# A change to a kernel

A Trainium2 kernel in Tile. Each change is traced through the code before it is run; then its result is given, and at the end why.

## The inputs

From the reference program:

~~~python
D_MODEL = 1024
BATCH = 1
SEQ = 256
DEPTH = 1
D_MIX = D_MODEL
HEAD_DIM = 64
NSA_HEADS = 8
NSA_KV_HEADS = 2
NSA_WIDTH = NSA_HEADS * HEAD_DIM
KV_W = NSA_KV_HEADS * HEAD_DIM
CONV_GROUPS = 8
CONV_WIDTH = D_MIX - NSA_WIDTH
CONV_K = 3
CMP_BLK = 32
CMP_STRIDE = 16
SEL_BLK = 64
SEL_TOPN = 8
WINDOW = 512
Q_BLK = 64
FORCE_SCORE = 1e4
REL_BUCKETS = 32
REL_MAX_DIST = 128
PEER_HEADS = 8
PEER_NKEYS = 128
PEER_EXPERTS = PEER_NKEYS * PEER_NKEYS
PEER_QDIM = 128
PEER_TOPK = 16
PEER_CHUNK = 128
EPS = 1e-6
IN_SIZES = (NSA_WIDTH, KV_W, KV_W, KV_W, KV_W, KV_W, KV_W, NSA_HEADS * 3,
            CONV_WIDTH, CONV_WIDTH, CONV_WIDTH)
IN_COLS = sum(IN_SIZES)
SPLIT_POINTS = tuple(int(v) for v in np.cumsum(IN_SIZES)[:-1])
ATT_HEADS = 8
ATT_HEAD_DIM = 128
ATT_WIDTH = ATT_HEADS * ATT_HEAD_DIM
MOBA_BLOCK = 256
MOBA_TOPK = 3
Q_CHUNK = 128
ROPE_THETA = 500000.0
ROPE_DIM = ATT_HEAD_DIM // 4
GDN_HEADS = 8
GDN_KDIM = 128
GDN_VDIM = 128
GDN_KWIDTH = GDN_HEADS * GDN_KDIM
def setup_inputs(seed=0):
    out = dict(first_inputs(seed))
    for name, value in second_inputs(seed + 1).items():
        if name != "x":
            out[name + "_2"] = value
    return out
def setup_inputs(seed=0):
    import zlib
    import numpy as np
    out = dict(_drawn_inputs(seed))
    spreads = {}
    factors = {'ln_ffn_g': 2.837, 'cmp_pe_k': 8.0, 'norm_attn_g': 3.153, 'norm_conv_g': 3.226}
    for name, (base, spread) in spreads.items():
        noise = np.random.default_rng([zlib.crc32(name.encode()), seed]).standard_normal(out[name].shape)
        drawn = base * np.exp(spread * noise) if base else spread * noise
        out[name] = __import__('jax').numpy.asarray(drawn.astype(out[name].dtype))
    for name, factor in factors.items():
        out[name] = (out[name] * factor).astype(out[name].dtype)
    return out
~~~

## The kernel

This version passes the check below. Parts that the changes do not touch are left out, as marked.

~~~python
import numpy as np
from contextlib import ExitStack
import concourse.bass as bass
import concourse.tile as tile
from concourse import mybir
from concourse._compat import with_exitstack
F32 = mybir.dt.float32
F32R = mybir.dt.float32r
F16 = mybir.dt.float16
I32 = mybir.dt.int32
U32 = mybir.dt.uint32
AF = mybir.ActivationFunctionType
ALU = mybir.AluOpType
AX = mybir.AxisListType
PSUM = bass.MemoryType.PSUM
EPS = 1e-6
NEG = -1e30
class Loads:
    def __init__(self, eng, pool, order, ahead, tag):
        self.eng, self.pool, self.order, self.n, self.tag = eng, pool, order, ahead, tag
        self.loaded = self.used = 0
        self.cap = len(order)
        self.t = {}
    def fill(self):
        while self.loaded < min(self.used + self.n, self.cap):
            t = self.pool.tile([128, 1024], F32, tag=self.tag, name=self.tag)
            self.eng.dma_start(t, self.order[self.loaded])
            self.t[self.loaded] = t
            self.loaded += 1
    def next(self):
        self.fill()
        t = self.t.pop(self.used)
        self.used += 1
        return t
class Splits:
    def __init__(self, nc, loads, pool, ahead):
        self.nc, self.loads, self.pool, self.n = nc, loads, pool, ahead
        self.eng = nc.vector
        self.cut = self.used = 0
        self.hl = {}
        self.part = None
        self.alt = {}
    def upper(self, n=3):
        if self.part is None and self.cut < min(self.used + n, len(self.loads.order)):
            t = self.loads.next()
            h, l = self.alt[self.cut]() if self.cut in self.alt else [self.pool.tile([128, 1024], F32R, tag=n, name=n) for n in ("wh", "wl")]
            self.nc.scalar.copy(h, t)
            self.part = t, h, l
    def fill(self, n=None):
        n = self.n if n is None else n
        while self.cut < min(self.used + n, len(self.loads.order)):
            self.upper(n)
            t, h, l = self.part
            self.eng.tensor_tensor(l, t, h.bitcast(F32), op=ALU.subtract)
            self.hl[self.cut] = (h, l)
            self.cut += 1
            self.part = None
            self.loads.fill()
    def take(self, n):
        self.fill(n)
        r = [self.hl.pop(self.used + i) for i in range(n)]
        self.used += n
        return r
    def next(self):
        self.fill(1)
        r = self.hl.pop(self.used)
        self.used += 1
        self.fill()
        return r
class Robin:
    def __init__(self, width):
        self.active, self.queue, self.width = [], [], width
    def add(self, gen):
        self.queue.append(gen)
    def step(self):
        if self.queue and len(self.active) < self.width:
            self.active.append(self.queue.pop(0))
        for g in list(self.active):
            try:
                next(g)
            except StopIteration:
                self.active.remove(g)
        return bool(self.active or self.queue)
    def drain(self):
        while self.step():
            pass
def split3(nc, out, pairs, mid=None):
    n = len(pairs)
    for i, ((wh, wl), (xh, xl)) in enumerate(pairs):
        if mid is not None:
            mid(i)
        nc.tensor.matmul(out, lhsT=wh, rhs=xh, start=(i == 0), stop=False)
        nc.tensor.matmul(out, lhsT=wh, rhs=xl, start=False, stop=False)
        nc.tensor.matmul(out, lhsT=wl, rhs=xh, start=False, stop=(i == n - 1))
@with_exitstack
def tile_block(ctx, tc, a, VEC, out):
    nc = tc.nc
    V, S, P, T = nc.vector, nc.scalar, nc.gpsimd, nc.tensor
    ctx.enter_context(tc.manual_schedule())
    const = ctx.enter_context(tc.tile_pool(reuse_waits="tile", name="const", bufs=1))
    raw = ctx.enter_context(tc.tile_pool(reuse_waits="tile", name="raw", bufs=4))
    spl = ctx.enter_context(tc.tile_pool(reuse_waits="tile", name="spl", bufs=3))
    act = ctx.enter_context(tc.tile_pool(reuse_waits="tile", name="act", bufs=1))
    mmp = ctx.enter_context(tc.tile_pool(reuse_waits="tile", name="mmp", bufs=2, space=PSUM))
    xT = act.tile([128, 8, 256], F32, name="xT")
    vec = const.tile([128, a["vec"].shape[1]], F32, name="vec")
    blobs = {"vec": vec}
    def vc(name, i=0, n=None):
        b, o, w = VEC[name]
        return blobs[b][:, o + i:o + i + (w - i if n is None else n)]
    cn = vc
    ones = const.tile([128, 128], F32, name="ones")
    epst = const.tile([128, 1], F32, name="epst")
    V.memset(ones, 1.0)
    V.memset(epst, EPS)
    hH = act.tile([128, 8, 256], F32R, name="hH")
    hL = act.tile([128, 8, 256], F32R, name="hL")
    modT = const.tile([128, 48], F32, name="modT")
# ... lines 119 to 121 left out
    nsa = ph1.enter_context(tc.tile_pool(reuse_waits="tile", name="nsa", bufs=1))
    n2 = ph1.enter_context(tc.tile_pool(reuse_waits="tile", name="n2", bufs=2))
    mp = ExitStack()
    modp = mp.enter_context(tc.tile_pool(reuse_waits="tile", name="modp", bufs=1))
    modr = mp.enter_context(tc.tile_pool(reuse_waits="tile", name="modr", bufs=8))
    crow = modp.tile([1, 1024], F32, name="crow")
# ... lines 128 to 136 left out
    cb_ = modp.tile([128, 1024], F32, name="cb_")
    def warm(ps, n):
        for _ in range(n):
            T.matmul(ps[:, 0:128], lhsT=ones, rhs=ones, start=True, stop=True)
    for i in range(2):
        ps = mmp.tile([128, 512], F32, tag="mm", name="cps_")
# ... lines 143 to 145 left out
    def col_sums(ps, sq, first, last):
        for tt in range(2):
            T.matmul(ps[:, tt:tt + 1], lhsT=sq[:, 128 * tt:128 * tt + 128], rhs=ones[:, 0:1], start=first and tt == 0, stop=last,
                     skip_group_check=True)
    def spread(out, r, dg):
        for tt in range(2):
            V.tensor_scalar(dg[:, tt], cn("ident"), r[:, tt:tt + 1], None, op0=ALU.mult)
        T.matmul(out, lhsT=ones, rhs=dg.rearrange("p t k -> p (t k)"), start=True, stop=True)
    def rstd(ps, n, out):
        r = n2.tile([128, 2], F32, tag="rcol", name="rcol")
        S.activation(r, ps, AF.Sqrt, bias=epst, scale=1.0 / n)
        V.reciprocal(r, r)
        spread(out, r, n2.tile([128, 2, 128], F32, tag="rs", name="dg", bufs=1))
    def mod_col():
        if m1.used == 48:
            return
        u = ordr[m1.used]
        t = m1.next()
        V.tensor_tensor_reduce(t, t, cb_, 1.0, 0.0, ALU.mult, ALU.add, modT[:, u:u + 1])
        m1.fill()
    kall = nsa.tile([128, 528], F32, name="kall")
    zc = nsa.tile([128, 4, 258], F32, name="zc")
    vrep = nsa.tile([16, 128], F32, name="vrep")
    for t in (kall, zc, vrep):
        V.memset(t, 0.0)
    pooled = []
    def pool_mod():
        u = ordr[m1.used]
        m1.n = 0
        t = m1.next()
        P.tensor_tensor(t, t, cb_, op=ALU.mult)
        pooled.append((t, u))
    def sum_mod():
        t, u = pooled.pop(0)
        S.activation(t, t, AF.Copy, accum_out=modT[:, u:u + 1])
        m1.n = 8 - len(pooled)
        m1.fill()
    A1 = const.tile([128, 8], F32, name="A1")
    A2 = const.tile([128, 8], F32, name="A2")
    b1p = const.tile([128, 8], F32, name="b1p")
    sq = nsa.tile([128, 8, 256], F32, tag="sq", name="sq")
    xr = nsa.tile([128, 8, 256], F32, tag="xr", name="xr")
    nsav = nsa.tile([128, a["nsav"].shape[1]], F32, name="nsav")
    blobs["nsav"] = nsav
    cw1 = nsa.tile([128, 2, 16, 64], F32, tag="cw1", name="cw1")
    bias = nsa.tile([128, 8, 256], F32, name="bias")
    S.activation(sq, xT, AF.Square)
    V.tensor_scalar(b1p, vc("bmod", 8, 8), 1.0, None, op0=ALU.add)
    ps = mmp.tile([128, 256], F32, tag="mm", name="ss")
    warm(ps, 6)
    for k in range(8):
        col_sums(ps, sq[:, k], k == 0, k == 7)
    def spare():
        t = nsa.tile([128, 2, 1024], F32R, tag="cw1", name="wx")
        return t[:, 0], t[:, 1]
    ws.alt[2] = spare
    w1.n = 0
    ws.eng = P
    ws.fill(2)
    ws.eng = V
    ws.fill(3)
    mod_col()
    mod_col()
    pb = mmp.tile([128, 256], F32, tag="mm", name="rbc")
    rs = n2.tile([128, 256], F32, tag="aff2", name="rs", bufs=1)
    rstd(ps[:, 0:2], 1024, pb)
    S.copy(rs, pb)
    for k in range(2):
        P.tensor_tensor(xr[:, k], xT[:, k], rs, op=ALU.mult)
    for k in range(8):
        while m1.used < 2 * k + 2:
            mod_col()
        V.tensor_scalar(A1[:, k:k + 1], modT[:, 8 + k:9 + k], b1p[:, k:k + 1], vc("lnmix", k, 1), op0=ALU.add, op1=ALU.mult)
        V.tensor_tensor(modT[:, k:k + 1], modT[:, k:k + 1], vc("bmod", k, 1), op=ALU.add)
        t = n2.tile([128, 256], F32, tag="aff", name="aff")
        S.activation(t, xr[:, k], AF.Identity, bias=modT[:, k:k + 1], scale=A1[:, k:k + 1])
        S.copy(hH[:, k], t)
        (V if k == 7 else P).tensor_tensor(hL[:, k], t, hH[:, k].bitcast(F32), op=ALU.subtract)
        if k < 6:
            P.tensor_tensor(xr[:, k + 2], xT[:, k + 2], rs, op=ALU.mult)
    w1.n = 4
    w1.fill()
    hooks, marks = [], {3, 7}
    def half_way(i):
        if i in marks:
            for f in hooks:
                f()
    def unit_T(parts=None, ps=None):
        H, L = ws.next()
        ps = mmp.tile([128, 256], F32, tag="mm", name="pj") if ps is None else ps
        split3(nc, ps, [((H[:, 128 * k:128 * k + 128], L[:, 128 * k:128 * k + 128]), x) for k, x in enumerate(parts or h_parts)], half_way)
        return ps
    def units_T(outs, parts, between=None, order=None):
        hl = ws.take(len(outs))
        for k in order or range(8):
            xh, xl = parts[k]
            if between is not None:
                between(k)
            for ps, (H, L) in zip(outs, hl):
                wh, wl = H[:, 128 * k:128 * k + 128], L[:, 128 * k:128 * k + 128]
                T.matmul(ps, lhsT=wh, rhs=xh, start=(k == (order or [0])[0]), stop=False)
                T.matmul(ps, lhsT=wh, rhs=xl, start=False, stop=False)
                T.matmul(ps, lhsT=wl, rhs=xh, start=False, stop=(k == (order or [7])[-1]))
        ws.fill(1)
    h_parts = [(hH[:, k], hL[:, k]) for k in range(8)]
    kcT = nsa.tile([128, 2, 256], F32, name="kcT")
    qT = nsa.tile([128, 4, 256], F32, name="qT")
    vN = nsa.tile([128, 2, 256], F32, name="vN")
    gT = nsa.tile([24, 256], F32, name="gT")
    gN = nsa.tile([128, 2, 24], F32, name="gN")
    oc = nsa.tile([128, 4, 256], F32, name="oc")
    oa = nsa.tile([128, 4, 256], F32, name="oa")
    sqcm = nsa.tile([128, 8, 256], F32, tag="sq", name="sqcm")
    sqc, sqm = sqcm[:, 0:4], sqcm[:, 4:8]
    px = ph1.enter_context(tc.tile_pool(reuse_waits="tile", name="px", bufs=2, space=PSUM))
    def proj():
        o2 = [mmp.tile([128, 256], F32, tag="mm", name="pj") for _ in range(2)] + [px.tile([128, 256], F32, tag="o", name="pj")]
        scr = px.tile([128, 128], F32, tag="t", name="scr")
        units_T(o2, h_parts, lambda k: warm(scr, 12 if k == 0 else 5 if k > 1 else 0))
        for i in range(2):
            S.copy(kcT[:, i], o2[i])
        yield
        S.activation(gT, o2[2][0:24], AF.Tanh, scale=0.5)
        yield
        for m in range(4):
            S.activation(qT[:, m], unit_T(), AF.Copy, scale=0.125)
            if m == 2:
                for tt in range(2):
                    pt = px.tile([128, 24], F32, tag="s1", name="pg", bufs=1)
                    T.transpose(pt, gT[:, 128 * tt:128 * tt + 128], cn("ident")[0:24, 0:24])
                    V.tensor_scalar(gN[:, tt], pt, 0.5, 0.5, op0=ALU.mult, op1=ALU.add)
            yield
        for i in range(2):
            S.copy(kall[:, 256 * i:256 * i + 256], unit_T())
            yield
        ps = [px.tile([128, 256], F32, tag=t, name="pv", bufs=1) for t in ("s1", "s0")]
        for u in range(2):
            H, L = ws.next()
            for tt in range(2):
                s = slice(128 * tt, 128 * tt + 128)
                for kk in range(4):
                    k = 4 * u + kk
                    cs = slice(256 * kk, 256 * kk + 256)
                    T.matmul(ps[tt], lhsT=hH[:, k, s], rhs=H[:, cs], start=(k == 0), stop=False)
                    T.matmul(ps[tt], lhsT=hH[:, k, s], rhs=L[:, cs], start=False, stop=False)
                    T.matmul(ps[tt], lhsT=hL[:, k, s], rhs=H[:, cs], start=False, stop=(k == 7))
                half_way(3 + 4 * tt)
            if u == 1:
                for tt in range(2):
                    S.copy(vN[:, tt], ps[tt])
            yield
        for i in range(4):
            ccs = n2.tile([128, 256], F32, tag="cc", name="cc")
            S.copy(ccs, unit_T())
            yield
            V.tensor_tensor(zc[:, i, 2:258], unit_T(), ccs, op=ALU.mult)
            yield
            y = n2.tile([128, 256], F32, tag="y", name="y")
            w = lambda j: vc("convw", 3 * i + j, 1)
            V.tensor_scalar(y, zc[:, i, 2:258], w(2), None, op0=ALU.mult)
            V.scalar_tensor_tensor(y, zc[:, i, 1:257], w(1), y, ALU.mult, ALU.add)
            V.scalar_tensor_tensor(y, zc[:, i, 0:256], w(0), y, ALU.mult, ALU.add)
            V.tensor_tensor(oc[:, i], unit_T(), y, op=ALU.mult)
            yield
            S.activation(sqc[:, i], oc[:, i], AF.Square)
    kcmp = kall[:, 512:528]
    PcT = nsa.tile([128, 2, 128], F32, name="PcT")
    Vbd = nsa.tile([128, 4, 128], F32, name="Vbd")
    def compress():
        for i, (w2, pen) in enumerate((("wk2", "pek"), ("wv2", "pev"))):
            blk = n2.tile([128, 2, 16, 15], F32, tag="blk", name="blk")
            for g in range(2):
                src = kcT[64 * g:64 * g + 64, i]
                for u in range(2):
                    win = bass.AP(tensor=src.tensor, offset=src.offset + u, ap=[src.ap[0], [2, 16], [16, 15]])
                    pe = vc(pen)[64 * g:64 * g + 64, u:32:2]
                    V.tensor_tensor(blk[64 * u:64 * u + 64, g], win, pe.unsqueeze(2).to_broadcast([64, 16, 15]), op=ALU.add)
                yield
            ps = px.tile([64, 2, 16], F32, tag="t", name="cps")
            for j in range(16):
                T.matmul(ps[:, :, 0:15], lhsT=cw1[:, i, j], rhs=blk[:, :, j], start=(j == 0), stop=(j == 15))
            yield
            gl = n2.tile([128, 16], F32, tag="gl", name="gl")
            for g in range(2):
                S.activation(gl[64 * g:64 * g + 64, 0:15], ps[:, g, 0:15], AF.Gelu_apprx_tanh)
            yield
            if i == 0:
                p2 = px.tile([128, 16], F32, tag="t", name="cp2")
                T.matmul(p2[:, 0:15], lhsT=vc(w2), rhs=gl[:, 0:15], start=True, stop=True)
                yield
                V.tensor_copy(kcmp[:, 0:15], p2[:, 0:15])
            else:
                p2 = px.tile([16, 128], F32, tag="t", name="cp3")
                T.matmul(p2[0:15], lhsT=gl[:, 0:15], rhs=vc(w2), start=True, stop=True)
                yield
                V.tensor_copy(vrep[0:15], p2[0:15])
                p3 = px.tile([128, 128], F32, tag="t", name="cp4")
                T.matmul(p3, lhsT=cn("rep")[0:16], rhs=vrep, start=True, stop=True)
                yield
                V.tensor_tensor(Vbd, cn("hm").rearrange("p (m c) -> p m c", m=4), p3.unsqueeze(1).to_broadcast([128, 4, 128]), op=ALU.mult)
    def cmp_attn():
        while units[0] < 6:
            yield
        for tt in range(2):
            ps = [px.tile([128, 4, 16], F32, tag="t", name="sc") for _ in range(2)]
            for h in range(8):
                p0 = 64 * (h // 4)
                T.matmul(ps[h // 4][:, h % 4], lhsT=qT[p0:p0 + 64, h % 4, 128 * tt:128 * tt + 128], rhs=kcmp[p0:p0 + 64],
                         start=True, stop=True)
            if tt == 0:
                start_heads()
            yield
            e = n2.tile([128, 8, 16], F32, tag="ce", name="ce")
            m = n2.tile([128, 8, 1], F32, tag="cm", name="cm")
            for g in range(2):
                V.tensor_tensor(e[:, 4 * g:4 * g + 4], ps[g], vc("cbias", 128 * tt + 64 * g, 64).rearrange("p (h n) -> p h n", h=4), op=ALU.add)
            V.tensor_reduce(m, e, axis=AX.X, op=ALU.max)
            V.tensor_tensor(e, e, m.to_broadcast([128, 8, 16]), op=ALU.subtract)
            S.activation(e, e, AF.Exp)
            yield
            V.tensor_reduce(m, e, axis=AX.X, op=ALU.add)
            V.reciprocal(m, m)
            V.scalar_tensor_tensor(m, gN[:, tt].rearrange("p (h b) -> p h b", b=3)[:, :, 0:1], cn("rowm")[:, tt:tt + 1], m, ALU.mult, ALU.mult)
            V.tensor_tensor(e, e, m.to_broadcast([128, 8, 16]), op=ALU.mult)
            pt = px.tile([128, 128], F32, tag="o", name="ct")
            T.transpose(pt, e.rearrange("p h n -> p (h n)"), cn("ident"))
            yield
            S.copy(PcT[:, tt], pt)
    ops = {}
    def head(h):
        m, g = h % 4, h // 4
        p0 = 64 * g
        while units[0] < 8:
            yield
        s1 = px.tile([128, 512], F32, tag="s1", name="s1", bufs=1)
        s0 = px.tile([128, 256], F32, tag="s0", name="s0", bufs=1)
        ks = kall[p0:p0 + 64, 0:512]
        T.matmul(s1, lhsT=qT[p0:p0 + 64, m, 128:256], rhs=ks, start=True, stop=True)
        T.matmul(s0, lhsT=qT[p0:p0 + 64, m, 0:128], rhs=ks.rearrange("p (b k) -> p b k", b=2)[:, :, 0:128], start=True, stop=True)
        yield
        e1 = n2.tile([128, 2, 256], F32, tag="e1", name="e1")
        e0 = n2.tile([128, 2, 128], F32, tag="e0", name="e0")
        mx = n2.tile([128, 4], F32, tag="mx", name="mx")
        sm = n2.tile([128, 4], F32, tag="sm", name="sm")
        for b in range(2):
            V.tensor_tensor_reduce(e0[:, b], s0[:, 128 * b:128 * b + 128], bias[:, h, 128:256], 1.0, NEG, ALU.add, ALU.max, mx[:, b:b + 1])
            V.tensor_tensor_reduce(e1[:, b], s1[:, 256 * b:256 * b + 256], bias[:, h], 1.0, NEG, ALU.add, ALU.max, mx[:, 2 + b:3 + b])
        V.tensor_scalar(mx, mx, -1.0, None, op0=ALU.mult)
        marked["scores"] += 1
        yield
        for b in range(2):
            S.activation(e0[:, b], e0[:, b], AF.Exp, bias=mx[:, b:b + 1], accum_out=sm[:, b:b + 1])
            S.activation(e1[:, b], e1[:, b], AF.Exp, bias=mx[:, 2 + b:3 + b], accum_out=sm[:, 2 + b:3 + b])
        yield
        V.reciprocal(sm, sm)
        V.tensor_tensor(sm.rearrange("p (t b) -> p t b", t=2), sm.rearrange("p (t b) -> p t b", t=2), gN[:, :, 3 * h + 1:3 * h + 3], op=ALU.mult)
        for b in range(2):
            V.tensor_scalar(e0[:, b], e0[:, b], sm[:, b:b + 1], None, op0=ALU.mult)
            V.tensor_scalar(e1[:, b], e1[:, b], sm[:, 2 + b:3 + b], None, op0=ALU.mult)
        yield
        t0 = px.tile([128, 2, 256], F32, tag="t", name="t0")
        t1 = px.tile([128, 2, 128], F32, tag="t", name="t1")
        for b in range(2):
            T.transpose(t0[:, b, 0:128], e0[:, b], cn("ident"))
            T.transpose(t0[:, b, 128:256], e1[:, b, 0:128], cn("ident"))
            T.transpose(t1[:, b], e1[:, b, 128:256], cn("ident"))
        yield
        p0t = n2.tile([128, 2, 256], F32, tag="p0", name="p0t")
        p1t = n2.tile([128, 2, 128], F32, tag="p1", name="p1t")
        S.copy(p0t, t0)
        V.tensor_copy(p1t, t1)
        marked["copies"] += 1
        yield
        if g == 0:
            ops[m] = px.tile([128, 256], F32, tag="o", name="ops")
            T.matmul(ops[m], lhsT=Vbd[:, m], rhs=PcT.rearrange("p t k -> p (t k)"), start=True, stop=False, skip_group_check=True)
        o = ops[m]
        for b in range(2):
            vs = lambda kt: vN[:, kt, 128 * b + 64 * g:128 * b + 64 * g + 64]
            last = (b == 1 and g == 1)
            T.matmul(o[p0:p0 + 64], lhsT=vs(0), rhs=p0t[:, b], start=False, stop=False, skip_group_check=True)
            T.matmul(o[p0:p0 + 64, 128:256], lhsT=vs(1), rhs=p1t[:, b], start=False, stop=last, skip_group_check=True)
        yield
        if g == 1:
            S.copy(oa[:, m], ops.pop(m))
            S.activation(sqm[:, m], oa[:, m], AF.Square)
    marked = {"scores": 0, "copies": 0, "heads": 0}
    mix = {}
    def counted(g):
        yield from g
        marked["heads"] += 1
    def norm_conv():
        while marked["scores"] < 8:
            yield
        ps = px.tile([128, 256], F32, tag="s0", name="ss", bufs=1)
        for i in range(4):
            col_sums(ps, sqc[:, i], i == 0, i == 3)
        yield
        while marked["copies"] < 8:
            yield
        S.activation(dum, epst, AF.Sqrt)
        ssa[0] = px.tile([128, 256], F32, tag="o", name="ssa")
        for i in range(3):
            col_sums(ssa[0], sqm[:, i], i == 0, False)
        r = px.tile([128, 256], F32, tag="s1", name="rc", bufs=1)
        rstd(ps[:, 0:2], 512, r)
        sum_mod()
        sum_mod()
        yield
        yield from halves(oc, 4, r, [(hH[:, k], hL[:, k]) for k in range(4, 8)])
    def halves(src, k0, r, hl):
        last = None
        for k in range(5):
            if k < 4:
                t = n2.tile([128, 256], F32, tag="aff", name="aff")
                V.scalar_tensor_tensor(t, src[:, k], vc("nmix", k0 + k, 1), r, ALU.mult, ALU.mult)
                S.copy(hl[k][0], t)
            if last is not None:
                V.tensor_tensor(hl[k - 1][1], last, hl[k - 1][0].bitcast(F32), op=ALU.subtract)
            last = t
            yield
    ssa = [None]
    dum = const.tile([128, 1], F32, name="dum")
    rr = Robin(1)
    def start_heads():
        marks.clear()
        marks.update((3, 7))
        rr.width = 3
        for m in range(4):
            rr.add(counted(head(m)))
            rr.add(counted(head(m + 4)))
    def beside():
        rr.step()
        units[1] += 1
        if units[0] > 9 and m1.used < 34 and (units[1] % 2 == 0 or units[0] < 14):
            mod_col()
    units = [0, 0]
    hooks.append(beside)
    for _ in proj():
        units[0] += 1
        n = units[0]
        if n == 1:
            nc.sync.dma_start(nsav, a["nsav"])
            for i in range(2):
                nc.sync.dma_start(cw1[:, i], a["cw1"][i])
            nc.sync.dma_start(bias, a["rbias"])
        if n == 4:
            marks.clear()
            marks.update((3, 7))
            rr.add(compress())
            rr.add(cmp_attn())
        if n == 5:
            m1.cap = 48
            m1.fill()
        if n == 8:
            ws.eng = P
    rr.active.append(norm_conv())
    ws.fill(3)
    for _ in range(6):
        pool_mod()
    while marked["heads"] < 8:
        rr.step()
    rr.drain()
    hooks.clear()
    ahl = nsa.tile([128, 2, 4, 256], F32R, tag="xr", name="ahl")
    col_sums(ssa[0], sqm[:, 3], False, True)
    ra = px.tile([128, 256], F32, tag="s0", name="ra", bufs=1)
    rstd(ssa[0][:, 0:2], 512, ra)
    sum_mod()
    sum_mod()
    parts = [(ahl[:, 0, k], ahl[:, 1, k]) for k in range(4)]
    for _ in halves(oa, 0, ra, parts):
        pass
    parts += [(hH[:, k], hL[:, k]) for k in range(4, 8)]
    ws.alt[ws.used + 3] = spare
    sq2 = nsa.tile([128, 8, 256], F32, tag="sq", name="sq2")
    banks = [(mmp, "mm", None), (mmp, "mm", None), (px, "s1", 1), (px, "t", None), (px, "t", None)]
    def bank(k):
        p, tag, b = banks[k % 5]
        return p.tile([128, 256], F32, tag=tag, name="pj", **({"bufs": b} if b else {}))
    o8 = [bank(k) for k in range(3)]
    units_T(o8, parts, None, [4, 5, 6, 7, 0, 1, 2, 3])
    ss2 = px.tile([128, 256], F32, tag="o", name="ss2")
    sum_mod()
    sum_mod()
    for k in range(8):
        if 3 <= k + 2 < 8:
            o8.append(unit_T(parts, bank(k + 2)))
        V.tensor_tensor(modT[:, 16 + k:17 + k], modT[:, 16 + k:17 + k], vc("bmod", 16 + k, 1), op=ALU.add)
        V.scalar_tensor_tensor(xT[:, k], o8[k], modT[:, 16 + k:17 + k], xT[:, k], ALU.mult, ALU.add)
        S.activation(sq2[:, k], xT[:, k], AF.Square)
        if k > 1:
            col_sums(ss2, sq2[:, k - 2], k == 2, False)
        while m1.used < min(36 + 2 * k, 48):
            mod_col()
    col_sums(ss2, sq2[:, 6], False, False)
    V.tensor_tensor(modT[:, 24:48], modT[:, 24:48], vc("bmod", 24, 24), op=ALU.add)
    V.scalar_tensor_tensor(A2, modT[:, 32:40], 1.0, vc("lnffn"), ALU.add, ALU.mult)
    col_sums(ss2, sq2[:, 7], False, True)
    rs2 = px.tile([128, 256], F32, tag="s0", name="rs2", bufs=1)
    rstd(ss2[:, 0:2], 1024, rs2)
    warm(px.tile([128, 128], F32, tag="o", name="scr"), 0)
    prev = None
    for k in range(9):
        if k < 8:
            t = n2.tile([128, 256], F32, tag="aff", name="aff")
            V.scalar_tensor_tensor(t, xT[:, k], A2[:, k:k + 1], rs2, ALU.mult, ALU.mult)
            S.activation(hH[:, k], t, AF.Identity, bias=modT[:, 24 + k:25 + k])
        if prev is not None:
            V.scalar_tensor_tensor(hL[:, k - 1], prev, modT[:, 23 + k:24 + k], hH[:, k - 1].bitcast(F32), ALU.add, ALU.subtract)
        prev = t
    q2 = [mmp.tile([128, 256], F32, tag="mm", name="pj") for _ in range(2)]
    units_T(q2, h_parts)
    mp.close()
    ph1.close()
    NK = 128
    NA = 29
    HALF = 64
    GS = 1024.0
    NA_SEG = [16 // (i + 1) for i in range(8)]
    SEG = [sum(NA_SEG[:i]) for i in range(9)]
    NC = SEG[8] + 8
    pe_ = ExitStack()
    ou = ExitStack()
    pk_p = pe_.enter_context(tc.tile_pool(reuse_waits="tile", name="pk_p", bufs=1))
    actp = pe_.enter_context(tc.tile_pool(reuse_waits="tile", name="actp", bufs=NA + 1))
    dsp = ctx.enter_context(tc.tile_pool(name="dsp", bufs=1, space=bass.MemoryType.DRAM))
    dact = dsp.tile([HALF - NA, 128, 256], F32, name="dact")
    wp = pe_.enter_context(tc.tile_pool(reuse_waits="tile", name="wp", bufs=2))
    gps = pe_.enter_context(tc.tile_pool(reuse_waits="tile", name="gps", bufs=2, space=PSUM))
    G = pk_p.tile([128, HALF, 256], F32, name="G")
    iT = pk_p.tile([128, 2, 256], F16, name="iT")
    gB = pk_p.tile([128, 2, 256], F16, name="gB")
    iota2 = pk_p.tile([128, 128, 2], F16, name="iota2")
    V.tensor_copy(iota2, cn("iota").unsqueeze(2).to_broadcast([128, 128, 2]))
    ro = ExitStack()
    rp1 = ro.enter_context(tc.tile_pool(reuse_waits="tile", name="rp1", bufs=1))
    rp2 = ro.enter_context(tc.tile_pool(reuse_waits="tile", name="rp2", bufs=2))
    rps = ro.enter_context(tc.tile_pool(reuse_waits="tile", name="rps", bufs=1, space=PSUM))
    pk = [actp.tile([128, 2, 128], F32, tag="act", name="pk") for _ in range(4)]
    qp = [actp.tile([128, 256], F32, tag="act", name="qp") for _ in range(8)]
    for i in range(4):
        nc.sync.dma_start(pk[i], a["pk"][:, 256 * i:256 * i + 256].rearrange("p (h k) -> p h k", h=2))
    pu = [a["pu"][j] for j in range(NK)]
    pv = [a["pv"][j] for j in range(NK)]
    seq = []
    for half in range(2):
        j0 = half * HALF
        ahead = NA if half else HALF
        seq += [("u", j0 + j) for j in range(ahead)]
        seq.append(("g", half))
        for j in range(HALF):
            seq.append(("v", j0 + j))
            if ahead + j < HALF:
                seq.append(("u", j0 + ahead + j))
    ul = Loads(nc.sync, raw, [pu[j] if k == "u" else pv[j] for k, j in seq if k != "g"], 4, "raw")
    us = Splits(nc, ul, spl, 2)
    for h in range(2):
        S.copy(qp[h], q2[h])
    us.eng = V
    for h in range(2, 8):
        if h == 7:
            us.fill(1)
        ps = unit_T()
        if h == 7:
            us.fill(2)
        S.copy(qp[h], ps)
    scs = {}
    def scores(tt):
        ts_ = slice(128 * tt, 128 * tt + 128)
        for p in range(2):
            for hh in range(2):
                ps = rps.tile([128, 4, 128], F32, tag=f"sc{p}{hh}", name="rsc")
                for h4 in range(4):
                    h = 4 * hh + h4
                    T.matmul(ps[:, h4], lhsT=qp[h][64 * p:64 * p + 64, ts_], rhs=pk[h // 2][64 * p:64 * p + 64, h % 2], start=True, stop=True)
                    scs[tt, h, p] = ps[:, h4]
    def top16(chains, n):
        wks = [rp2.tile([128, n], F32, tag="wk", name="wk") for _ in chains]
        for (s, v, x) in chains:
            V.max(v[:, 0:8], s)
        for (s, v, x) in chains:
            V.max_index(x[:, 0:8], v[:, 0:8], s)
        for (s, v, x), wk in zip(chains, wks):
            V.match_replace(wk, v[:, 0:8], s, NEG)
        for (s, v, x), wk in zip(chains, wks):
            V.max(v[:, 8:16], wk)
        for (s, v, x), wk in zip(chains, wks):
            V.max_index(x[:, 8:16], v[:, 8:16], wk)
    def routing(tt):
        ts_ = slice(128 * tt, 128 * tt + 128)
        v16 = rp1.tile([128, 8, 2, 16], F32, tag="v16", name="v16")
        ix = rp1.tile([128, 8, 2, 16], U32, tag="ix", name="ix")
        for h in range(8):
            top16([(scs[tt, h, p], v16[:, h, p], ix[:, h, p]) for p in range(2)], 128)
            yield 2.0, 0.0
        if tt == 0:
            scores(1)
        xf = rp1.tile([128, 8, 2, 16], F32, tag="xf", name="xf")
        V.tensor_copy(xf, ix)
        V.tensor_scalar(xf[:, :, 0], xf[:, :, 0], 128.0, None, op0=ALU.mult)
        yield 0.4, 0.0
        cs = rp1.tile([128, 8, NC], F32, tag="cs", name="cs")
        ce = rp1.tile([128, 8, NC], F32, tag="ce", name="ce")
        for dst, src in ((cs, v16), (ce, xf)):
            for i in range(8):
                n = NA_SEG[i]
                V.tensor_tensor(dst[:, :, SEG[i]:SEG[i] + n], src[:, :, 1, 0:n], src[:, :, 0, i:i + 1].to_broadcast([128, 8, n]), op=ALU.add)
            V.tensor_tensor(dst[:, :, SEG[8]:NC], src[:, :, 0, 8:16], src[:, :, 1, 0:1].to_broadcast([128, 8, 8]), op=ALU.add)
            yield 1.0, 0.0
        tv = rp1.tile([128, 8, 16], F32, tag="tv", name="tv")
        tx = rp1.tile([128, 8, 16], U32, tag="tx", name="tx")
        txf = rp1.tile([128, 8, 16], F32, tag="txf", name="txf")
        for h in range(0, 8, 2):
            top16([(cs[:, i], tv[:, i], tx[:, i]) for i in (h, h + 1)], NC)
            yield 1.3, 0.0
        V.tensor_copy(txf, tx)
        gt = rp1.tile([128, 8, 16], F32, tag="gt", name="gt")
        sm = rp1.tile([128, 8, 1], F32, tag="sm", name="sm")
        V.tensor_tensor(gt, tv, tv[:, :, 0:1].to_broadcast([128, 8, 16]), op=ALU.subtract)
        yield 0.4, 0.0
        ev = rp1.tile([128, 8, 16], F32, tag="ev", name="ev")
        eqs = []
        for h in range(8):
            eq = rp2.tile([128, 16, NC], F32, tag="eq", name="eq")
            V.tensor_tensor(eq, cn("iota")[:, 0:NC].unsqueeze(1).to_broadcast([128, 16, NC]),
                            txf[:, h].unsqueeze(2).to_broadcast([128, 16, NC]), op=ALU.is_equal)
            P.tensor_tensor(eq, eq, ce[:, h].unsqueeze(1).to_broadcast([128, 16, NC]), op=ALU.mult)
            if h == 0:
                S.activation(gt, gt, AF.Exp)
            eqs.append(eq)
            yield 0.9, 1.85
            if h:
                V.tensor_reduce(ev[:, h - 1], eqs.pop(0), axis=AX.X, op=ALU.add)
                yield 0.9, 0.0
        V.tensor_reduce(sm, gt, axis=AX.X, op=ALU.add)
        V.reciprocal(sm, sm)
        V.tensor_tensor(gt, gt, sm.to_broadcast([128, 8, 16]), op=ALU.mult)
        yield 0.6, 0.0
        V.tensor_reduce(ev[:, 7], eqs.pop(0), axis=AX.X, op=ALU.add)
        yield 0.9, 0.0
        yield 0.3, 0.0
        pe = gps.tile([128, 128], F32, tag="g", name="pe")
        pg = gps.tile([128, 128], F32, tag="g", name="pg")
# ... lines 690 to 692 left out
        ei = rp1.tile([128, 128], I32, tag="ei", name="ei")
        e2 = rp1.tile([128, 2, 128], I32, tag="e2", name="e2")
# ... lines 695 to 698 left out
        r1 = rp1.tile([128, 128], F32, tag="r1", name="r1")
# ... lines 700 to 703 left out
    def gates(half, tt):
        built = made = None
        for b in range(18):
# ... lines 707 to 709 left out
            if built is not None:
                A8, Bk, t0 = built
                ps = gps.tile([128, 8, HALF], F32, tag="g", name="gp")
# ... lines 713 to 716 left out
            if b < 16:
                t0 = 128 * tt + 8 * b
                A8 = wp.tile([128, 4, 128, 2], F16, tag="A8", name="A8")
                B8 = wp.tile([128, 4, HALF, 2], F16, tag="B8", name="B8")
                Bk = wp.tile([128, 2, 4, HALF, 2], F16, tag="Bk", name="Bk")
                def bc(x, n):
                    return x[:, t0:t0 + 8].rearrange("p (q b) -> p q b", b=2).unsqueeze(2).to_broadcast([128, 4, n, 2])
# ... lines 724 to 729 left out
    def aux0():
        scores(0)
        yield 0.1, 0.0
        for tt in range(2):
            yield from routing(tt)
            yield from gates(0, tt)
    def aux1():
        for tt in range(2):
            yield from gates(1, tt)
    acts, wgt, wts = {}, {}, {}
    def gated(j):
        w = wp2.tile([128, 256], F32, tag="w", name="w")
        V.tensor_tensor(w, acts.pop(j), G[:, j % HALF], op=ALU.mult)
        wgt[j] = w
    def parts(j):
        w = wgt.pop(j)
        wh = wp2.tile([128, 256], F32R, tag="whh", name="whh")
        wl = wp2.tile([128, 256], F32R, tag="wll", name="wll")
        S.copy(wh, w)
        V.tensor_tensor(wl, w, wh.bitcast(F32), op=ALU.subtract)
        wts[j] = (wh, wl)
    clk = dict(pe=0.0, dve=0.0, pool=0.0)
    state = dict(aux=aux0())
    def run_aux():
        while state["aux"] is not None and clk["dve"] < clk["pe"] + SLACK:
            c = next(state["aux"], None)
            if c is None:
                state["aux"] = None
                break
            now = clk["pe"]
            clk["dve"] = max(clk["dve"], now) + c[0]
            if c[1]:
                clk["pool"] = max(clk["pool"], now, clk["dve"]) + c[1]
    def mid_aux(i):
        if i != 4:
            return
        clk["pe"] += 1.31
        run_aux()
    def pick():
        now = clk["pe"]
        if state["aux"] is not None and max(clk["pool"], now) + 2.35 <= now + AHEAD:
            clk["pool"] = max(clk["pool"], now) + 2.35
            return P
        clk["dve"] = max(clk["dve"], now) + 1.14
        return V
    SLACK, AHEAD = 1.0, 4.0
    for kind, j in seq:
        if kind == "u":
            us.eng = pick()
            H, L = us.next()
            ps = mmp.tile([128, 256], F32, tag="mm", name="au")
            split3(nc, ps, [((H[:, 128 * k:128 * k + 128], L[:, 128 * k:128 * k + 128]), x) for k, x in enumerate(h_parts)], mid_aux)
            if NA <= j < HALF:
                t = wp.tile([128, 256], F32, tag="out", name="aout", bufs=3)
                S.activation(t, ps, AF.Gelu_apprx_tanh)
                nc.scalar.dma_start(dact[j - NA], t)
            else:
                t = actp.tile([128, 256], F32, tag="act", name="act")
# ... lines 788 to 791 left out
        elif kind == "g":
# ... lines 793 to 795 left out
            if j == 0:
                ro.close()
                wp2 = pe_.enter_context(tc.tile_pool(reuse_waits="tile", name="wp2", bufs=2))
                outp = ou.enter_context(tc.tile_pool(reuse_waits="tile", name="outp", bufs=1, space=PSUM, side="right"))
                po = [outp.tile([128, 2, 256], F32, name=f"po{i}") for i in range(4)]
        else:
# ... lines 802 to 810 left out
            if j + NA < HALF:
                acts[j + NA] = actp.tile([128, 256], F32, tag="act", name="act")
                nc.sync.dma_start(acts[j + NA], dact[j])
            wh, wl = wts.pop(j)
            H, L = us.next()
# ... lines 816 to 825 left out
    b2 = ctx.enter_context(tc.tile_pool(reuse_waits="tile", name="b2", bufs=1))
    ring = ctx.enter_context(tc.tile_pool(reuse_waits="tile", name="ring", bufs=1))
    def big(name, i, dt=F32):
        return ring.tile([128, 2048], dt, tag=f"big{i}", name=name)
    def heads(t):
        return t.rearrange("p (h t) -> p h t", h=8)
    w3 = ctx.enter_context(tc.tile_pool(reuse_waits="tile", name="w3", bufs=2))
    blk2 = b2.tile([128, a["blk2"].shape[1]], F32, name="blk2")
# ... lines 834 to 838 left out
    wpre = b2.tile([128, 8], F32, name="wpre")
# ... lines 840 to 842 left out
    nmp = nm.enter_context(tc.tile_pool(reuse_waits="tile", name="nmp", bufs=3))
    S.activation(dum, epst, AF.Sqrt)
    sA = mmp.tile([128, 256], F32, tag="mm", name="sA")
    sB = mmp.tile([128, 256], F32, tag="mm", name="sB")
    for k in range(8):
        V.scalar_tensor_tensor(xT[:, k], po[k // 2][:, k % 2], modT[:, 40 + k:41 + k], xT[:, k], ALU.mult, ALU.add)
        q1 = nmp.tile([128, 256], F32, tag="q1", name="q1")
        q2 = nmp.tile([128, 256], F32, tag="q2", name="q2")
# ... lines 851 to 855 left out
    qs = ctx.enter_context(tc.tile_pool(reuse_waits="tile", name="qs", bufs=2, space=PSUM))
    r1 = b2.tile([128, 256], F32, name="r1")
    r12 = nmp.tile([128, 256], F32, tag="r12", name="r12", bufs=1)
# ... lines 859 to 865 left out
    for k in range(8):
        t = nmp.tile([128, 256], F32, tag="aff", name="aff")
# ... lines 868 to 875 left out
    TU = ring.tile([128, 8, 2, 2, 128], F32, tag="TU", name="TU")
    Tm, Um = TU[:, :, :, 0], TU[:, :, :, 1]
    bv = big("bv", 6).rearrange("p (h t d) -> p h t d", h=8, t=2)
    R = b2.tile([128, 256], F32, name="R")
    RC = b2.tile([128, 2, 128], F32, name="RC")
    bC = b2.tile([128, 2, 32], F32, name="bC")
    MA = b2.tile([128, 8, 2, 384], F32, name="MA")
    se = ExitStack()
    sep = se.enter_context(tc.tile_pool(reuse_waits="tile", name="sep", bufs=1))
    sel = sep.tile([128, 24, 128], F32R, name="sel")
    RH = sep.tile([128, 256], F32R, name="RH")
    RL = sep.tile([128, 256], F32R, name="RL")
# ... lines 888 to 890 left out
    dsc = ctx.enter_context(tc.tile_pool(name="dsc", bufs=1, space=bass.MemoryType.DRAM))
    dM = dsc.tile([16, 128, 128], F32, name="dM")
    dT = dsc.tile([128, 2, 256], F32, name="dT")
    small = ExitStack()
    sp = small.enter_context(tc.tile_pool(reuse_waits="tile", name="sp", bufs=1))
    rows = lambda nm: sp.tile([8, 256], F32, name=nm)
    x_, u_, z_, z2, p_ = [rows(n) for n in ("x_", "u_", "z_", "z2", "p_")]
    bT = sp.tile([64, 256], F32, name="bT")
    ea = sp.tile([8, 1], F32, name="ea")
# ... lines 900 to 927 left out
        for tt in range(2):
            s = slice(128 * tt, 128 * tt + 128)
            V.tensor_tensor_scan(R[0:8, s], ones[0:8], p_[:, s], 0.0, ALU.mult, ALU.add)
    ssq = qs.tile([128, 256], F32, tag="a", name="ssq")
    def conv_unit(ch):
        ps = unit_T()
        w = lambda j: vc("convw2", 4 * ch + j, 1)
        y = w3.tile([128, 256], F32, tag="y", name="y", bufs=3)
        S.activation(y, ps, AF.Copy, scale=w(3))
        for j in (2, 1, 0):
            d = 3 - j
            V.scalar_tensor_tensor(y[:, d:256], ps[:, 0:256 - d], w(j), y[:, d:256], ALU.mult, ALU.add)
        ws.upper()
        return y
    late = []
    def silu(dst, y):
        th = w3.tile([128, 256], F32, tag="th", name="th")
        S.activation(th, y, AF.Tanh)
        V.scalar_tensor_tensor(dst, th, 1.0, y, ALU.add, ALU.mult)
    def sum_sq(h, i, z):
        q1 = w3.tile([128, 256], F32, tag="q1", name="q1", bufs=3)
        S.activation(q1, kq[h][:, i], AF.Square)
        late.append(lambda: T.matmul(ssq, lhsT=vc(z, 8 - h, 128), rhs=q1, start=(h == 0 and i == 0), stop=(h == 7 and i == 1)))
    rr_ = sp.tile([128, 256], F32, name="rr_")
    def key_rows():
# ... lines 953 to 961 left out
        for tt in range(2):
            s = slice(128 * tt, 128 * tt + 128)
            pt = qs.tile([128, 192], F32, tag="c", name="pt2")
# ... lines 965 to 969 left out
    def gdn_head(h):
        gb = qs.tile([128, 256], F32, tag="a", name="gb")
        rb = qs.tile([128, 2, 256], F32, tag="b", name="rb")
        s1 = qs.tile([128, 2, 128], F32, tag="a", name="gs1")
        s0 = qs.tile([128, 2, 256], F32, tag="b", name="gs0")
# ... lines 975 to 978 left out
        T.matmul(s0, lhsT=kq[h][:, 0, 0:128], rhs=kq[h], start=True, stop=True)
        yield
        e = sep.tile([128, 3, 128], F32, tag="e", name="e", bufs=2)
        dc = w3.tile([128, 1], F32, tag="dc", name="dc")
# ... lines 983 to 988 left out
        e2 = sep.tile([128, 2, 384], F32, tag="e2", name="e2")
# ... lines 990 to 992 left out
        for c, src, tt in ((0, s0[:, :, 0:128], 0), (1, s1, 1), (2, s0[:, :, 128:256], 0)):
# ... lines 994 to 997 left out
    def v_head(h, vt):
        pt = qs.tile([128, 2, 128], F32, tag="a", name="vt")
        for tt in range(2):
            T.transpose(pt[:, tt], vt[:, 128 * tt:128 * tt + 128], cn("ident"))
        V.tensor_tensor(bv[:, h], pt, bC[:, :, h:h + 1].to_broadcast([128, 2, 128]), op=ALU.mult)
    inv, atp = ExitStack(), ExitStack()
    iv = {}
    def open_inv():
        small.close()
        se.close()
        iv["p"] = inv.enter_context(tc.tile_pool(reuse_waits="tile", name="ivp", bufs=1))
        iv["w"] = inv.enter_context(tc.tile_pool(reuse_waits="tile", name="ivw", bufs=2))
        iv["a"] = atp.enter_context(tc.tile_pool(reuse_waits="tile", name="atp", bufs=2))
    def invert():
        p = iv["p"]
        D_ = p.tile([128, 16, 16], F32, name="D_")
        TT = p.tile([128, 2, 16, 16], F32, name="TT")
        pr_ = p.tile([128, 256], F32, name="pr_")
# ... lines 1016 to 1038 left out
        def blocks(l, q):
            cl = iv["w"].tile([128, 2, 2, 128], F32, tag="cl", name="cl")
            for i in range(2):
                P.tensor_tensor(cl[:, i], MA[:, 2 * q + i, 0, 0:256].rearrange("p (t d) -> p t d", t=2),
                                vc("lv", 128 * l, 128).unsqueeze(1).to_broadcast([128, 2, 128]), op=ALU.mult)
            return cl
        nxt = blocks(0, 0)
        for l in range(3):
            for q in range(4):
# ... lines 1048 to 1051 left out
                px_ = qs.tile([128, 2, 2, 128], F32, tag="a", name="lx")
# ... lines 1053 to 1055 left out
                xs = iv["w"].tile([128, 2, 2, 128], F32, tag="xs", name="xs")
                S.copy(xs, px_)
                yield
                pu_ = qs.tile([128, 2, 2, 128], F32, tag="b", name="lu")
# ... lines 1060 to 1062 left out
                if l < 2:
                    pt_ = qs.tile([128, 2, 2, 128], F32, tag="b", name="lt")
# ... lines 1065 to 1070 left out
    def gdn_out(h):
        uu = iv["w"].tile([128, 2, 128], F32, tag="uu", name="uu", bufs=3)
        p1 = qs.tile([128, 128], F32, tag="a", name="p1")
# ... lines 1074 to 1077 left out
        p2 = qs.tile([128, 128], F32, tag="b", name="p2")
# ... lines 1079 to 1082 left out
        p3 = qs.tile([128, 128], F32, tag="a", name="p3")
# ... lines 1084 to 1087 left out
        po_ = qs.tile([128, 2, 128], F32, tag="b", name="po_")
# ... lines 1089 to 1093 left out
        for tt in range(2):
            jk = w3.tile([128, 128], F32, tag="jk", name="jk")
            S.activation(jk, bv[:, h, tt], AF.Square, accum_out=gss[:, 2 * h + tt:2 * h + tt + 1])
    gss = b2.tile([128, 16], F32, name="gss")
    def norm_b(h):
# ... lines 1099 to 1102 left out
        for tt in range(2):
            V.tensor_scalar(bv[:, h, tt], bv[:, h, tt], gss[:, 2 * h + tt:2 * h + tt + 1], None, op0=ALU.mult)
        yield
        pt = qs.tile([128, 256], F32, tag="c", name="gt2")
        for tt in range(2):
# ... lines 1108 to 1112 left out
    def rope():
        prev = None
        for g in range(4):
            for x in (qa, ka):
                xs_ = x[0:32, 2 * g:2 * g + 2]
                sw = iv["a"].tile([32, 2, 256], F32, tag="sw", name="sw")
# ... lines 1119 to 1132 left out
    def att_head(h):
        while len(roped) <= h // 2:
            yield
        s = qs.tile([128, 384], F32, tag="c", name="as")
# ... lines 1137 to 1139 left out
        e = iv["a"].tile([128, 384], F32, tag="ae", name="ae", bufs=3)
        mx = w3.tile([128, 4], F32, tag="amx", name="amx", bufs=3)
# ... lines 1142 to 1154 left out
        pt = qs.tile([128, 384], F32, tag="c", name="ap")
# ... lines 1156 to 1158 left out
        pT = iv["a"].tile([128, 384], F32, tag="apT", name="apT")
# ... lines 1160 to 1163 left out
        o = qs.tile([128, 256], F32, tag="c", name="ao")
# ... lines 1165 to 1168 left out
    def two_part(dst, src, hs):
        for h in hs:
            S.activation(dst[0][:, h], src[:, h], AF.Copy, scale=0.5)
            V.scalar_tensor_tensor(dst[1][:, h], src[:, h], 0.5, dst[0][:, h].bitcast(F32), ALU.mult, ALU.subtract)
            yield
    def silu_gate(z):
        ps = unit_T()
        t = w3.tile([128, 256], F32, tag="th", name="th")
        S.activation(t, ps, AF.Tanh, scale=0.5)
        V.scalar_tensor_tensor(z, t, 1.0, ps, ALU.add, ALU.mult)
        ws.upper()
    gd, at, misc = Robin(1), Robin(1), Robin(1)
    pace = [(0, 0, 0), (1, 1, 1)]
    def slot(i=1):
        for r, n in zip((gd, at, misc), pace[i]):
            for _ in range(n):
                r.step()
    hooks.append(lambda: slot(0))
    marks.clear()
    marks.add(4)
    recip1()
    misc.add(decay())
# ... lines 1191 to 1233 left out
    for n in range(2):
        ps = [mmp.tile([128, 512], F32, tag="mm", name="pva") for _ in range(2)]
        for u in range(4):
            H, L = ws.next()
# ... lines 1238 to 1249 left out
        for tt in range(2):
            S.copy(va[:, tt, 512 * n:512 * n + 512], ps[tt])
    at.width = 3
# ... lines 1253 to 1257 left out
    for h in range(9):
        y = conv_unit(16 + h) if h < 8 else None
        if prev is not None:
            vt = w3.tile([128, 256], F32, tag="vt", name="vt")
# ... lines 1262 to 1282 left out
    alp = inv.enter_context(tc.tile_pool(reuse_waits="tile", name="alp", bufs=1))
    aH, aL = heads(big("aH", 4, F32R)), alp.tile([128, 8, 256], F32R, name="aL")
    at.width = 1
# ... lines 1286 to 1289 left out
    def first_out():
        for k in range(8):
            V.scalar_tensor_tensor(xT[:, k], xT[:, k], vc("lnfin", k, 1), r1, ALU.mult, ALU.mult)
            yield
# ... lines 1294 to 1302 left out
    def branch(xh, xl):
        H, L = ws.next()
        ps = mmp.tile([128, 256], F32, tag="mm", name="br")
        split3(nc, ps, [((H[:, 128 * k:128 * k + 128], L[:, 128 * k:128 * k + 128]), (xh[:, k], xl[:, k])) for k in range(8)], half_way)
        return ps
# ... lines 1308 to 1316 left out
    mHL = ring.tile([128, 2, 8, 256], F32R, tag="TU", name="mHL")
    mH, mL = mHL[:, 0], mHL[:, 1]
    x3n = big("x3n", 6).rearrange("p (t d) -> p t d", t=2)
    def transposed():
        for k in range(8):
            pt = qs.tile([128, 2, 128], F32, tag="c", name="xt")
            for tt in range(2):
                T.transpose(pt[:, tt], xT[:, k, 128 * tt:128 * tt + 128], cn("ident"))
            yield
            S.copy(x3n[:, :, 128 * k:128 * k + 128], pt)
            yield
# ... lines 1328 to 1330 left out
    fin = ctx.enter_context(tc.tile_pool(reuse_waits="tile", name="fin", bufs=2))
    postw = fin.tile([128, 1024], F32, name="postw", bufs=1)
    nc.gpsimd.dma_start(postw, bass.AP(tensor=a["postw"].tensor, offset=a["postw"].offset, ap=[[0, 128], [1, 1024]]))
    for k in range(8):
        t = w3.tile([128, 256], F32, tag="y", name="ob", bufs=3)
# ... lines 1336 to 1342 left out
    st = fin.tile([128, 2, 2], F32, name="st")
    rf = fin.tile([128, 2], F32, name="rf")
    pw = {}
    S.activation(dum, epst, AF.Sqrt)
    for n in range(2):
        pf = [qs.tile([128, 512], F32, tag="ab"[n], name="pf") for _ in range(2)]
        ns = slice(512 * n, 512 * n + 512)
        for u in range(4):
            H, L = ws.next()
# ... lines 1352 to 1359 left out
        for tt in range(2):
            jk = fin.tile([128, 512], F32, tag="jk", name="jk")
            S.activation(jk, pf[tt], AF.Square, accum_out=st[:, tt, n:n + 1])
            pw[tt, n] = fin.tile([128, 512], F32, tag=f"pw{tt}{n}", name="pw", bufs=1)
            V.tensor_tensor(pw[tt, n], pf[tt], postw[:, ns], op=ALU.mult)
    for tt in range(2):
# ... lines 1366 to 1373 left out
def _t_unit(w, cols):
    k = w.shape[0] // 128
    n = len(cols)
    u = w[:, cols].reshape(k, 128, n).transpose(1, 0, 2)
    if n < 128:
        u = np.concatenate([u, np.zeros((128, k, 128 - n), w.dtype)], axis=2)
    return u.reshape(128, k * 128)
def _n_units(w, c0, n):
    k = w.shape[0] // 128
    per = 1024 // n
    u = w[:, c0:c0 + n].reshape(k // per, per, 128, n).transpose(0, 2, 1, 3)
    return [u[i].reshape(128, 1024) for i in range(k // per)]
def _col(v):
    return v.reshape(-1, 128).T
def _bucket(dist):
    n = np.maximum(dist, 0)
    lr = np.log(np.maximum(n, 1).astype(np.float32) / np.float32(16)) / np.float32(np.log(128 / 16))
    large = 16 + (lr * np.float32(16)).astype(np.int32)
    return np.where(n < 16, n, np.minimum(large, 31))
VEC = {}
def _vec(blob, parts):
    off = 0
    for name, a in parts:
        VEC[name] = (blob, off, a.shape[1])
        off += a.shape[1]
    return np.concatenate([a.astype(np.float32, copy=False) for _, a in parts], axis=1)
def layout(inp):
    g = {k: np.asarray(v) for k, v in inp.items()}
    f32 = np.float32
    L = {}
# ... lines 1404 to 1436 left out
    def tu(base, i):
        return _t_unit(w2, r(base + 128 * i, base + 128 * i + 128))
# ... lines 1439 to 1452 left out
    def cw1(a):
        return a.reshape(16, 2, 64, 64).transpose(1, 2, 0, 3).reshape(128, 1024)
    L["cw1"] = np.stack([cw1(g["cmp_wk1"][0]), cw1(g["cmp_wv1"][0])])
    z = np.zeros((64, 64), f32)
    def bd(a):
        return np.block([[a, z], [z, a]])
    def pe(a):
        return np.concatenate([a.T, a.T], axis=0)
# ... lines 1461 to 1519 left out
def kernel(**inputs):
    import concourse.bacc as _bacc
    from concourse.bass_utils import run_bass_kernel_spmd as _run
    nc = _bacc.Bacc("TRN2", target_bir_lowering=False, num_devices=1)
    arrays = layout(inputs)
    aps = {n: nc.dram_tensor(n, v.shape, mybir.dt.from_np(v.dtype), kind="ExternalInput").ap() for n, v in arrays.items()}
    out = nc.dram_tensor("out", (256, 1024), F32, kind="ExternalOutput").ap()
    with tile.TileContext(nc) as tc:
        tile_block(tc, aps, VEC, out)
    r = _run(nc, [arrays], core_ids=[0])
    return r.results[0]["out"].reshape(1, 256, 1024)
~~~

## The check

Each version is built for the chip and then run in the instruction-level simulator with its race detector on. The run must end, and the outputs must be finite and agree with the reference within bounds. A version can fail by a data race, a semaphore race, a deadlock, NaN or inf, wrong values, a read of memory that it has not written, or a refusal by the build. The simulator fills memory that was never written with NaN and refuses most reads of bytes that still belong to an earlier tile. Tile gives a tile its slot at its first write; tiles of one tag take their slots in the order in which the code first writes them, while other ready work may be reordered; a deadlock over slots is found when the kernel is built.

## Change 1, to the kernel above

~~~diff
--- before.py
+++ after.py
@@ -352,7 +352,7 @@
                 p0 = 64 * (h // 4)
                 T.matmul(ps[h // 4][:, h % 4], lhsT=qT[p0:p0 + 64, h % 4, 128 * tt:128 * tt + 128], rhs=kcmp[p0:p0 + 64],
                          start=True, stop=True)
-            if tt == 0:
+            if tt == 1:
                 start_heads()
             yield
             e = n2.tile([128, 8, 16], F32, tag="ce", name="ce")
@@ -491,7 +491,7 @@
             nc.sync.dma_start(bias, a["rbias"])
         if n == 4:
             marks.clear()
-            marks.update((3, 7))
+            marks.update((2, 4, 7))
             rr.add(compress())
             rr.add(cmp_attn())
         if n == 5:
~~~

### Trace

1. Hunks.
   - Hunk 1: in `cmp_attn`, `start_heads()` is called on the trip `tt == 1`, not `tt == 0`. It sets `rr.width = 3`, resets `marks` to (3, 7) and queues eight heads, which use px tags s1, s0 (one slot each), t, o (two each), and n2 tags e0, e1, mx, sm, p0, p1.
   - Hunk 2: at `n == 4`, `marks` becomes {2, 4, 7}, so `beside` runs three times per `unit_T` until `start_heads` resets it. This also moves `units[1]` and the `mod_col` count.

2. Step counts before the heads. `compress` has 5 yields for i=0 and 6 for i=1, so its 12th `next` ends it; `cmp_attn` enters on step 13.
   - Old: two steps per unit, so 12 steps fill units[0] = 4..9 and step 13 falls at units[0] = 10.
   - New: steps 1-3, 4-6, 7-9, 10-12 fall at units[0] = 4, 5, 6, 7. The vN loop calls `half_way(3 + 4 * tt)`: 3 is no longer a mark, 7 is. So step 13 is at units[0] = 8 and step 14 at 9.

3. Does a head now start inside the vN loop? There `ps` holds s1 and s0 until `S.copy(vN[:, tt], ps[tt])`, and a head passes `while units[0] < 8`. A head writing s1 there would wait for a read later in program order.
   - Step 13 only issues the tt=0 scores, and step 14 the bias, max and Exp. Step 15 (units[0] = 10, i=2) transposes, and step 16 (i=4) copies PcT[:, 0], issues the tt=1 scores and calls `start_heads`.
   - `head(0)` enters on step 17, at i=7 of that unit, after both vN copies. The late start in hunk 1 is what closes this.

4. Inputs of the earlier `compress` and `cmp_attn`. kcT is copied before yield 1; cw1 and nsav are queued at n == 1. qT[:, 3] is written before yield 6, and gN in the m == 2 unit. kcmp and Vbd are written by step 12. Every write precedes its read.

5. Head timetable, P0 = step 17. A head takes eight `next` calls. `cmp_attn` does exp at P0, transpose at P1, the PcT[:, 1] copy and its end at P2. Starts: head0 P0, head4 P1, head1 P3, head5 P8, head2 P9, head6 P11, head3 P16, head7 P17.
   - PcT is first read by head0 at P6, after P2.
   - s1/s0: head0 reads at P1 ahead of head4's write in list order; likewise head5/head2 at P9 and head3/head7 at P17.

6. Does head1, now three steps earlier, exhaust e0/e1? Its first write is at P4; the two slots belong to head0 and head4. Head0's last reads, its transposes, are also at P4, and the list is [head0, head4, head1], so the release is issued first. Head6 against head5 at P12 has the same order. The remaining pairs are farther apart.

7. Tags t and o. t0/t1 live from a head's fifth call to its sixth: head0 copies at P5 before head4 transposes, and head1 transposes at P7. For o: ops[0] P6-P8, ops[1] P9-P15, ops[2] P15-P18, ops[3] P22-P24. Never more than two are live, and each second-group head finds its entry already made.

8. `norm_conv`. Units 11..21 supply P1..P22, so it first runs at P23 with all scores done. At P24 copies is 8. Head7 ends at P24, earlier in the list, freeing ops[3] before `ssa` is written. sqm[:, 0..2] were written at P8, P15 and P18. `pool_mod` runs before P23, so `sum_mod` finds entries.

9. `mod_col` count. Unit 10 now makes three calls: 9 for units 10-13 instead of 8. Units 14-21 make 16 calls numbered 28..43, eight even. m1.used goes 16 → 33, formerly 32, under the 34 cap. With the look-ahead of eight shown by `m1.n = 8 - len(pooled)`, 41 tiles are loaded; six pools reach 39.
   - The first `sum_mod` sets n = 3 and loads one more: five pooled plus three waiting fill the eight modr slots exactly.
   - The final loop reaches 48 at k = 6. Each column is finished no later than before. The order list is left out, but every entry is still consumed once.

10. PSUM. Score matmuls now occur while the vN groups are open. The Trainium skill's PSUM page says `first_mm` clears bits only in the written bank and quadrants; the scores are in t tiles, other banks, so the sums survive.

11. Forecast: nothing found fails. The riskiest access is a head's s1 write beside the vN accumulation; `if tt == 1:` moves it past `S.copy(vN[:, tt], ps[tt])`. The next closest is head1's e1 at P4, closed by list order. A pass is expected.

Verdict before the run: it passes the check (chance of passing: 92 in 100).

### Result

The version passed the check.

## Why change 1 passed

A near version deadlocked:

~~~text
DeadlockException: Deadlock detected!
Tile raw_821 (needed by I-822, InstDMACopy from kernel.py::27) is waiting for a slot of tag 'raw' (without tag= or offset=, a tile's tag is its name) of pool 'raw' (bufs=4); all of that tag's slots are held by raw_624, raw_678, raw_718, raw_758.
Tile s0_780 (needed by I-782, InstMatmult from kernel.py::384) is waiting for a slot of tag 's0' (without tag= or offset=, a tile's tag is its name) of pool 'px' (bufs=1); all of that tag's slots are held by pv_713.
If the tiles on a line above must be live at the same time, raise bufs= for their tag or give some of them another tag.
  line 1527, in kernel: with tile.TileContext(nc) as tc:
~~~

From that version to this one:

~~~diff
--- before.py
+++ after.py
@@ -353,5 +353,5 @@
                 T.matmul(ps[h // 4][:, h % 4], lhsT=qT[p0:p0 + 64, h % 4, 128 * tt:128 * tt + 128], rhs=kcmp[p0:p0 + 64],
                          start=True, stop=True)
-            if tt == 0:
+            if tt == 1:
                 start_heads()
             yield
~~~

The change adds marks, so rr steps run earlier, and the danger is a head starting while the vN loop's two `pv` tiles hold the single slots of tags s1 and s0. The near version has the same marks but calls `start_heads()` on `tt == 0`, which is step 13, at units[0] = 8. That call resets `marks` to (3, 7), so `half_way(3 + 4 * tt)` fires at 3 in the u = 1 pass, and head 0 enters there on step 14. It passes `while units[0] < 8` with units[0] = 9.

By then the tt = 0 matmuls of s1's `pv` are complete, so likely its `S.copy` ran and s1 was granted. The s0 matmul waits for pv_713, whose remaining tt = 1 matmuls follow on the same tensor queue. That is the message's s0_780 line. The raw_821 line is likely the weight stream backing up behind it.

With `if tt == 1:` the call falls on step 16, in the unit at units[0] = 10, and head 0 starts on step 17, after both `S.copy(vN[:, tt], ps[tt])`. Later reuse of s1 and s0 follows Robin's list order. The deciding rule, a slot granted at first write and one slot per tag while `tc.manual_schedule()` holds each engine to the written order, comes from the text of the check, the message, `bufs=1` and the code.

On a chip. No chip run of this version is shown, and a pass in the simulator leaves that open.

The trace in hindsight. The forecast was right, and step 3 decided it: heads start after the vN copies.

Step 3's "a head writing s1 there would wait" is true but stops short: the message lists only s0_780, held by pv_713, so in the near version s1's wait ended and s1 was granted. Step 11 is wrong to call "a head's s1 write" the riskiest access; the tile at risk was s0.

The recounts agree: step 13 at units[0] = 8, head 0 on step 17, starts P0, P1, P3, P8, P9, P11, P16, P17, and 33 for m1.used (16 + 9 + 8).

The look-ahead of eight in step 9 is inferred, as m1's construction is left out; the pass settles the slot doubts of steps 5 to 9, since a deadlock over slots is found when the kernel is built.

To carry over. When hook steps of interleaved generators are moved under `tc.manual_schedule()`, count on which step each generator first writes a single-slot PSUM tag, and check that the earlier holder's last matmul on the same queue is already issued and that its last read is not queued behind work that needs the new write.
